# A change to a kernel

A Trainium2 kernel in raw Bass. Each change is traced through the code before it is run; then its result is given, and at the end why.

## The inputs

From the reference program:

~~~python
D_MODEL = 1024
BATCH = 1
SEQ = 512
DEPTH = 1
CTX_LEN = 256
GRID_W = 64
EPS = 1e-6
NEG_INF = -1e30
GDN_HEADS = 4
GDN_DK = 128
GDN_DV = 128
GDN_QKV = GDN_HEADS * (2 * GDN_DK + GDN_DV)
GDN_WIDTH = GDN_HEADS * GDN_DV
SHORT_CONV = 5
CHUNK = 64
ATT_HEADS = 8
ATT_KV_HEADS = 2
ATT_GROUP = ATT_HEADS // ATT_KV_HEADS
ATT_HD = 64
ATT_WIDTH = ATT_HEADS * ATT_HD
ATT_KV_WIDTH = ATT_KV_HEADS * ATT_HD
WINDOW = 128
ATT_BLOCK = 128
ROPE_BASE = 10000.0
AXIS_DIM = ATT_HD // 2
STATE_SIZES = (GDN_QKV, 2 * GDN_HEADS, 2 * GDN_HEADS, ATT_KV_WIDTH, ATT_KV_WIDTH)
REST_SIZES = (GDN_WIDTH, ATT_WIDTH, ATT_WIDTH, D_MODEL, D_MODEL)
N_STATE = GDN_QKV + 4 * GDN_HEADS + 2 * ATT_KV_WIDTH
N_IN = N_STATE + GDN_WIDTH + 2 * ATT_WIDTH + 2 * D_MODEL
DEPTH_2 = 2
PLE_DIM = 256
D_MIX = D_MODEL
MLA_HEADS = 8
MLA_NOPE = 64
MLA_ROPE = 32
MLA_V = 64
Q_LORA = 256
KV_LORA = 128
DIL_HEADS = 8
DIL_HEAD_DIM = 64
DIL_CONFIGS = ((128, 1), (512, 4), (2048, 16))
D_FF = 2816
NEG = -1e30
def setup_inputs(seed=0):
    out = dict(first_inputs(seed))
    for name, value in second_inputs(seed + 1).items():
        if name != "x":
            out[name + "_2"] = value
    return out
def setup_inputs(seed=0):
    import zlib
    import numpy as np
    out = dict(_drawn_inputs(seed))
    spreads = {}
    factors = {'ctx': 2.717,
     'norm_w': 8.0,
     'b_mod': 5.661,
     'a_log': 2.91,
     'gdn_norm_w': 26.702,
     'q_norm_w': 8.0,
     'k_norm_w': 8.0,
     'sink': 8.0,
     'q_norm_2': 58.76,
     'kv_norm_2': 29.912,
     'group_out_norm_2': 26.24,
     'norm_gains_2': 5.724}
    for name, (base, spread) in spreads.items():
        noise = np.random.default_rng([zlib.crc32(name.encode()), seed]).standard_normal(out[name].shape)
        drawn = base * np.exp(spread * noise) if base else spread * noise
        out[name] = jnp.asarray(drawn.astype(out[name].dtype))
    for name, factor in factors.items():
        out[name] = (out[name] * factor).astype(out[name].dtype)
    return out
~~~

## The kernel

This version passes the check below. Parts that the changes do not touch are left out, as marked.

~~~python
import itertools
import math
from contextlib import ExitStack, contextmanager
import concourse.bass as bass
import numpy as np
from concourse import mybir
F32 = mybir.dt.float32
F32R = mybir.dt.float32r
I32 = mybir.dt.int32
ALU = mybir.AluOpType
ACT = mybir.ActivationFunctionType
AX = mybir.AxisListType.X
P = 128
D = 1024
KD = D // P
SEQ = 512
CTX = 256
TOK = SEQ + CTX
EPS = 1e-6
NEG = -1e30
HEADS = 4
# ... lines 22 to 33 left out
HD = 64
GK = 8
RAW = 4
HALF = SEQ // 2
SMALL = {}
def _small(*fields):
    at = 0
    for name, width in fields:
# ... lines 42 to 56 left out
        self.sem, self.base = sem, base
# ... lines 58 to 62 left out
        self.kit, self.at = kit, kit.space + unit * self.UNIT
    def __call__(self, name, shape, dtype=F32):
# ... lines 65 to 68 left out
class Kit:
    SEMS = 39
    def __init__(self, nc, ctx, dram):
# ... lines 72 to 81 left out
        self.w_used = ctx.enter_context(nc.semaphore("w_used"))
        sb = lambda n, s, d=F32: ctx.enter_context(nc.sbuf_tensor(n, s, d))
# ... lines 84 to 86 left out
        self.pairs = [ctx.enter_context(nc.psum_tensor(f"pair{i}", [P, 1024], F32)) for i in range(4)]
# ... lines 88 to 92 left out
    def par(self, name, a=0, b=None):
        at, width = SMALL[name]
        return self.small[:, at + a:at + (width if b is None else b)]
    def square(self, name):
        return self.squares[:, SQUARES.index(name), :]
# ... lines 98 to 138 left out
        last = eng.activation(self.w_hi[:, g % self.split].rearrange("p k n -> p (k n)")[:, c], self.w_raw[:, slot, c], ACT.Copy)
# ... lines 140 to 145 left out
        last = eng.tensor_tensor(self.w_lo[:, g % self.split].rearrange("p k n -> p (k n)")[:, c], self.w_raw[:, g % RAW, c],
                                 self.w_hi[:, g % self.split].rearrange("p k n -> p (k n)")[:, c].bitcast(F32), ALU.subtract)
# ... lines 148 to 180 left out
    def __init__(self, kit, sem, buf, src, tiles, gain, rstd, hi, lo, shift=None, offset=None):
        self.buf, self.src, self.tiles, self.gain, self.rstd, self.offset = buf, src, tiles, gain, rstd, offset
# ... lines 183 to 185 left out
        last = self.tiles if last is None else last
# ... lines 187 to 211 left out
        last = self.tiles if last is None else last
# ... lines 213 to 220 left out
class Entry:
# ... lines 222 to 227 left out
        self.kit, self.g0, self.gain, self.delta_gain, self.leave = kit, g0, gain, delta_gain, leave
# ... lines 229 to 238 left out
    def dve_tiles(self, dve, makes, inverse_at):
        kit, x = self.kit, self.kit.residual
        def scale(n):
# ... lines 242 to 282 left out
    def act_root(self, act, half):
        act.wait_ge(*self.folded(half + 1))
        act.activation(self.kit.rstd[:, cols(half)], self.kit.banks[self.SUM_BANK[half]][:, HALF:], ACT.Sqrt,
                       scale=1.0 / (32 * D), bias=self.kit.eps[:, 0:1]).then_inc(self.rooted.sem, 1)
# ... lines 287 to 301 left out
        kit, (half, t) = self.kit, divmod(n, KD)
# ... lines 303 to 307 left out
        last = matmul3(pe, kit.banks[self.FIRST_BANKS[m]][:, c], kit.w_tile(self.g0 + m, t),
                       (self.hi[:, t, c], self.lo[:, t, c]), t == 0, t == KD - 1)
# ... lines 310 to 329 left out
        kit, leave = self.kit, self.leave
# ... lines 331 to 361 left out
        kit, leave = self.kit, self.leave
# ... lines 363 to 373 left out
class Exit:
# ... lines 375 to 377 left out
        self.kit, self.factor, self.ends, self.full = kit, factor, ends, KD - len(ends)
# ... lines 379 to 393 left out
    def act_root(self, act, half):
        act.wait_ge(*self.out_summed(half + 1))
        act.activation(self.kit.rstd[:, cols(half)], self.kit.banks[self.SUM_BANK][:, cols(half)], ACT.Sqrt,
                       scale=1.0 / (D * self.factor ** 2),
# ... lines 398 to 427 left out
    at = (layer * NORMS + norm) * KD
# ... lines 429 to 431 left out
        self.kit, self.delta_gain, self.leave = kit, delta_gain, leave
# ... lines 433 to 455 left out
        kit, x = self.kit, self.kit.residual
# ... lines 457 to 500 left out
def beside_gemm(eng, make, g0, k_tiles, tiles, body, beside_first=None, beside_second=None):
# ... lines 502 to 516 left out
def fetch_ahead(kit, sp, g0, granules):
    for g in range(g0 + RAW, g0 + RAW + granules):
        kit.w_fetch(sp, g)
# ... lines 520 to 522 left out
        self.kit, self.pos_int, self.pos, self.ang, self.turns, self.half = kit, pos_int, pos, ang, turns, half
# ... lines 524 to 536 left out
        kit, step, n = self.kit, self.step, 0
# ... lines 538 to 575 left out
def spread_columns(kit, pe, columns, blocks, bank=1):
    for b in range(blocks):
        last = pe.matmul(kit.banks[bank][:, b * P:(b + 1) * P], columns[:, b:b + 1].to_broadcast([P, P]),
                         kit.square("ident"), start=True, stop=True)
# ... lines 580 to 582 left out
        self.kit, self.src, self.width, self.blocks, self.bank = kit, src, width, width // P, bank
# ... lines 584 to 623 left out
        self.kit, self.g0, self.parts, self.bank, self.rows, self.pair = kit, g0, parts, bank, rows, turned_pair
        self.in_rows, self.turned, self.biased = sem(name + "_in_rows"), sem(name + "_turned"), sem(name + "_biased")
        self.granules = KD * parts
    def pe_granule(self, pe, n):
        kit, g = self.kit, self.g0 + n
# ... lines 629 to 655 left out
def opening(kit, ctx_in, rstd_x, rstd_ctx, rstd_columns, spare, scaled_x):
    g0 = kit.take(16)
    q, k, v, qb, zb = spare
    with ExitStack() as ctx:
        sb = lambda n, s, d=F32: ctx.enter_context(kit.nc.sbuf_tensor(n, s, d))
        rows, mod = sb("mod_rows", [P, 2, 256]), sb("mod", [P, 2, KD, 2])
        roots, ctx_columns = sb("scale_roots", [P, 2, 4]), sb("ctx_columns", [P, 4])
        with stage(kit) as (block, sem):
            small_loaded, squares_loaded, pos_loaded = sem("small_loaded"), sem("squares_loaded"), sem("pos_loaded")
            cleared, c_ready = sem("cleared"), sem("c_ready")
# ... lines 666 to 748 left out
def project_state(kit, h_x, h_ctx, q, k, v, plain, normed, spare):
    nc, g0 = kit.nc, kit.granule
# ... lines 751 to 753 left out
    with ExitStack() as ctx:
        with stage(kit) as (block, sem):
            drained, cleared = sem("drained"), sem("cleared")
# ... lines 757 to 795 left out
            def _(act):
                def silu(t):
# ... lines 798 to 801 left out
                    else:
                        dst = (k if t < 2 * HEADS else v)[:, t % HEADS]
                        act.activation(dst[:, 0:SEQ], c[:, 0:SEQ], ACT.Silu)
                        act.activation(dst[:, SEQ:TOK], c[:, SEQ + 4:SEQ + 4 + CTX], ACT.Silu).then_inc(silu_done, 1)
                def body(t):
                    act.wait_ge(kit.w_used, g0 + t + 1)
                    x_bank, c_bank = banks(t)
                    if t < QKV_TILES:
                        if t == 0:
                            act.wait_ge(cleared, 1)
                        if t >= 2:
                            act.wait_ge(conv_ready, t - 1)
                        act.activation(padded[:, t % 2, 2:2 + SEQ], x_bank[:, :], ACT.Copy).then_inc(padded_ready, 1)
                        if t >= HEADS:
                            act.activation(padded[:, t % 2, SEQ + 6:SEQ + 6 + CTX], c_bank[:, 0:CTX],
                                           ACT.Copy).then_inc(padded_ready, 1)
# ... lines 818 to 821 left out
                    else:
                        dst = plain[t - QKV_TILES]
                        act.activation(dst[:, 0:SEQ], x_bank[:, :], ACT.Copy)
                        act.activation(dst[:, SEQ:TOK], c_bank[:, 0:CTX], ACT.Copy).then_inc(drained, 1)
# ... lines 826 to 839 left out
            def _(dve):
                def body(t):
# ... lines 842 to 846 left out
                    width = SEQ if t < HEADS else SEQ + 4 + CTX
                    taps = kit.par("conv_w", t * TAPS, (t + 1) * TAPS)
                    src, dst = padded[:, t % 2], conv[:, t % 2, 0:width]
                    dve.tensor_scalar(dst, src[:, 0:width], taps[:, 0:1], None, ALU.mult).then_inc(tap_done, 1)
                    for j in range(1, TAPS):
                        dve.wait_ge(tap_done, t * (TAPS - 1) + j)
                        tap = dve.scalar_tensor_tensor(dst, src[:, j:j + width], taps[:, j:j + 1], dst,
# ... lines 854 to 861 left out
                        of_ctx.dve_part(dve, 3 * t, min(3 * t + 3, KD))
                    body(t)
# ... lines 864 to 870 stand in the diff
    g0 = kit.take(TILES + KD)
    gain_q, gain_k = kit.par("q_norm_w"), kit.par("k_norm_w")
    halves = ((0, SEQ), (SEQ, TOK))
    items = ([(ka[:, a:b], 2, gain_k) for a, b in halves] + [(q[:, t], 1, P ** -0.5) for t in range(HEADS)]
             + [(k[:, t, a:b], 1, 1.0) for t in range(HEADS) for a, b in halves] + [(qb[:, t], 2, gain_q) for t in range(4)])
    width = [src.shape[-1] for src, _, _ in items]
# ... lines 877 to 880 left out
    first_row = lambda i: (i - batches[batch(i)][0]) * items[i][1]
    SIDE = ["a0", "a1", "v0", "v1", "v2", "v3", "v4", "v5", "ka", "k0", "k1", "k2", "k3", "q0", "q1", "k4", "k5", "q2", "q3"]
    with ExitStack() as ctx:
        sb = lambda n, s: ctx.enter_context(kit.nc.sbuf_tensor("hg_" + n, s, F32))
# ... lines 885 to 888 left out
        by_cos, by_sin = v[:, 0:2, 0:SEQ], v[:, 2:4, 0:SEQ]
        with stage(kit) as (block, sem):
            selected = sem("selected")
            drained, turned, side_read, k_copied = sem("drained"), sem("turned"), sem("side_read"), sem("k_copied")
# ... lines 893 to 898 stand in the diff
                sem("g_ready"), sem("g_summed"), sem("sums_copied"), sem("rest_ready"), sem("exp_g_ready"),
                sem("beta_ready"), sem("ends_ready"))
            modulated = Modulation(kit, sem, "mod", g0 + TILES, 1, 2, rows, kit.pairs[3])
# ... lines 902 to 904 left out
            spread_bank = lambda i: kit.banks[6 + i % 2][:, 0:width[i]]
            rope_src = [ka[:, 0:SEQ]] + [qb[:, t] for t in range(4)]
            rope_item, rope_name = [0, 14, 15, 16, 17], ["ka", "q0", "q1", "q2", "q3"]
            by_chunk = lambda x: x.rearrange("p (c n) -> p c n", n=8)
            flat = lambda x: x.rearrange("p d c h -> p (d c h)")
            over_chunks = lambda x: x[:, None, :].to_broadcast([P, NCH, 8])
            @block.sync
# ... lines 912 to 922 stand in the diff
                    pool.wait_ge(scaled, rope_item[r] + 1)
# ... lines 924 to 929 stand in the diff
            def _(pe):
                ident = kit.square("ident")
# ... lines 932 to 942 left out
                def early_tokens():
                    for c in range(4):
                        last = pe.transpose(side_bank("a0")[:, c * P:(c + 1) * P], va_t[:, c * P:(c + 1) * P], ident)
                    last.then_inc(turned, 1)
# ... lines 947 to 951 left out
                    last.then_inc(turned, 1)
                def tokens(src, name):
# ... lines 954 to 958 left out
                    last.then_inc(turned, 1)
# ... lines 960 to 980 left out
                def swap(r):
                    bank = side_free(rope_name[r])
                    pe.wait_ge(scaled, rope_item[r] + 1)
                    pe.matmul(bank, kit.square("swap_16"), rope_src[r], start=True, stop=True).then_inc(turned, 1)
# ... lines 985 to 1032 left out
                for n in range(KD):
# ... lines 1034 to 1052 left out
                    if n == 3:
                        pe.wait_ge(drained, TILES)
# ... lines 1055 to 1058 left out
            def _(act):
                def square_items(first, last):
                    for i in range(first, last):
                        if i >= 4:
                            act.wait_ge(summed, i - 3)
                        act.activation(squares[:, i % 4, 0:width[i]], items[i][0], ACT.Square).then_inc(squared, 1)
# ... lines 1065 to 1071 left out
                def drain(t):
                    act.wait_ge(kit.w_used, g0 + t + 1)
                    if t < 4:
                        act.activation(qb[:, t], kit.banks[t % RING], ACT.Copy).then_inc(drained, 1)
                    else:
                        act.activation(zb[:, t - 4], kit.banks[t % RING], ACT.Silu).then_inc(drained, 1)
                def copy_k(c):
                    name = f"k{c}"
                    act.wait_ge(turned, side_turned(name))
                    act.activation(k_tok[:, c].rearrange("p h n -> p (h n)"), side_bank(name), ACT.Copy).then_inc(k_copied, 1)
                kit.w_make_hi(act, g0)
                kit.w_make_hi(act, g0 + 1)
                act.wait_ge(turned, 2)
                square_items(0, 6)
                roots(0, HD)
                for t in range(1, TILES):
# ... lines 1088 to 1096 left out
                    if t == 3:
# ... lines 1098 to 1100 left out
                        act.activation(rate[:, :], kit.par("a_log"), ACT.Exp).then_inc(rate_ready, 1)
                        act.wait_ge(mag_ready, 1)
                        act.activation(e[:, :], mag[:, :], ACT.Exp, scale=-1.0).then_inc(exp_ready, 1)
# ... lines 1104 to 1110 left out
                        copy_k(1)
                    if t == 7:
# ... lines 1113 to 1120 stand in the diff
                act.activation(flat(exp_last), kit.banks[0][:, 0:48], ACT.Exp)
                modulated.act_rows(act)
            @block.vector
            def _(dve):
# ... lines 1125 to 1129 left out
                def copy_v(c):
                    name = f"v{c}"
                    dve.wait_ge(turned, side_turned(name))
# ... lines 1133 to 1136 left out
                def scale(i):
                    src, _, gain = items[i]
                    dve.wait_ge(spread, i + 1)
                    dve.scalar_tensor_tensor(src, src, gain, spread_bank(i), ALU.mult, ALU.mult).then_inc(scaled, 1)
                def rotate(r):
                    dve.wait_ge(turned, side_turned(rope_name[r]))
                    if r == 0:
                        dve.wait_ge(loaded, 16 * len(loads))
                    if r >= 2:
                        dve.wait_ge(rotated, r - 1)
# ... lines 1147 to 1159 stand in the diff
                dve.memset(single[:, 11:12], 1.0).then_inc(selected, 1)
                dve.memset(paired[0:HD, 6:7], 1.0)
                dve.memset(paired[HD:P, 7:8], 1.0).then_inc(selected, 1)
                dve.wait_ge(turned, 1)
                dve.tensor_copy(va[:, 0:4].rearrange("p c n -> p (c n)"), side_bank("a0")).then_inc(side_read, 1)
                dve.wait_ge(turned, 2)
# ... lines 1166 to 1174 left out
                for t in range(1, TILES):
# ... lines 1176 to 1210 left out
                    if t == 6:
# ... lines 1212 to 1217 left out
                        scale(14)
                        scale(15)
                scale(16)
# ... lines 1221 to 1226 stand in the diff
                dve.wait_ge(ends_ready, 1)
                dve.tensor_tensor(rest[:, :], kit.banks[0][:, 0:48], flat(big_g), ALU.subtract).then_inc(rest_ready, 1)
                dve.wait_ge(exp_g_ready, 1)
                dve.wait_ge(beta_ready, 2)
                dve.tensor_tensor(flat(beta_exp_g), flat(exp_g), flat(beta), ALU.mult)
# ... lines 1232 to 1245 stand in the diff
            scored, masked, peaked, sunk = sem("scored"), sem("masked"), sem("peaked"), sem("sunk")
            exped, turned, copied, summed, inverted, stored = (sem("exped"), sem("turned"), sem("copied"),
# ... lines 1248 to 1250 left out
            def _(pe):
                def score(i):
# ... lines 1253 to 1260 stand in the diff
                    if i >= 1:
# ... lines 1262 to 1268 stand in the diff
                    pe.wait_ge(copied, i + 1)
                    if job >= 2:
                        pe.wait_ge(stored, job - 1)
                    v = items[i]["values"]
                    for b in range(len(v)):
                        last = pe.matmul(out_bank(job)[:, 0:HD], p_turned[:, i % 2, b * P:(b + 1) * P], v[b],
                                         start=(b == 0), stop=(b == len(v) - 1))
                    last.then_inc(summed, 1)
                def features(f):
                    job = turned_by(f) - 1
                    pe.wait_ge(stored, max(job - 1, done_by(per * f + per - 1)))
                    for b in range(4):
# ... lines 1281 to 1297 stand in the diff
            def _(dve):
# ... lines 1299 to 1308 stand in the diff
                    dve.tensor_scalar(neg_peak[:, i % 4:i % 4 + 1], peak[:, i % 4:i % 4 + 1], floor, -1.0, ALU.max,
                                      ALU.mult).then_inc(peaked, 1)
                def invert(i):
                    dve.wait_ge(exped, i + 1)
                    if i >= 4:
                        dve.wait_ge(stored, done_by(i - 4))
                    dve.reciprocal(inv[:, i % 4:i % 4 + 1], total[:, i % 4:i % 4 + 1]).then_inc(inverted, 1)
                def store(i):
# ... lines 1317 to 1319 left out
                    dve.tensor_scalar(items[i]["out"], out_bank(job)[:, 0:HD], inv[:, i % 4:i % 4 + 1], None,
                                      ALU.mult).then_inc(stored, 1)
                def gate(f):
# ... lines 1323 to 1334 stand in the diff
                            gate(w // per - 1)
                gate(3)
# ... lines 1337 to 1356 stand in the diff
                    act.wait_ge(turned, i + 1)
                    if i >= 2:
# ... lines 1359 to 1367 stand in the diff
    beta, big_g = gate_cols[0], gate_cols[1]
    nc = kit.nc
    H, STEPS = 64, LEVELS - 1
    with ExitStack() as ctx:
        sb = lambda n, s: ctx.enter_context(nc.sbuf_tensor("inv_" + n, s, F32))
        low, near, x_mat = sb("low", [P, 2, 512]), sb("near", [P, 2, 512]), sb("x", [P, 2, 4 * H])
        a_mat, a_far, b_mat = sb("a", [P, 2, 2, 4 * H]), sb("a_far", [P, 2, 4 * H]), sb("b", [P, 2, 2, 4 * H])
        u_mat, t_mat, beta_far = sb("u", [P, 2, 2, 4 * H]), sb("t", [P, 2, 2, 4 * H]), sb("beta_far", [P, NCH, HEADS])
        heads = lambda x: x.rearrange("p (h n) -> p h n", h=HEADS)
        column = lambda x, width: x[:, :, None].to_broadcast([P, HEADS, width])
        square = lambda x: x[:, None, :].to_broadcast([P, HEADS, x.shape[1]])
        head_slices = [slice(h * P, (h + 1) * P) for h in range(HEADS)]
        small_slices = [slice(h * H, (h + 1) * H) for h in range(HEADS)]
        ident = kit.square("ident")
# ... lines 1382 to 1385 left out
        with stage(kit) as (block, sem):
# ... lines 1387 to 1399 left out
            def _(pe):
# ... lines 1401 to 1438 left out
                def blocks(out, stationary, moving):
# ... lines 1440 to 1549 left out
            def _(act):
# ... lines 1551 to 1588 left out
                for c in range(NCH):
# ... lines 1590 to 1604 left out
                    for d in DIRECTIONS:
                        act.wait_ge(u_summed[d], STEPS * (c + 1))
                        rows, columns = far_out[d], far_in[d]
                        act.activation(heads(inverse[:, d, c])[rows, :, columns], heads(bank[6 + d][:, 0:4 * H])[rows], ACT.Copy,
                                       scale=-1.0).then_inc(placed[d], 1)
# ... lines 1610 to 1648 left out
def delta_scan(kit, k, k_tok, v_tok, gate_cols, inverse, attend, q_dec, o):
    beta, _, _, beta_exp_g, exp_rest, exp_last = gate_cols
    order = ((4, 5, 0, 1, 2, 3), (5, 4, 3, 2, 1, 0))
    with ExitStack() as ctx:
        sb = lambda n, s: ctx.enter_context(kit.nc.sbuf_tensor("scan_" + n, s, F32))
# ... lines 1654 to 1657 left out
        heads = lambda x: x.rearrange("p (h n) -> p h n", h=HEADS)
# ... lines 1659 to 1780 left out
def closing(kit, o, yb, rstd_columns):
    GATES, RING, OUT = 20, 6, KD
    PAIRS = (3, 1, 2, 0)
    g0 = kit.take(GATES + KD + OUT)
    g1 = g0 + GATES
    g2 = g1 + KD
    with ExitStack() as ctx:
        sb = lambda n, s, d=F32: ctx.enter_context(kit.nc.sbuf_tensor(n, s, d))
# ... lines 1789 to 1795 left out
        with stage(kit) as (block, sem):
# ... lines 1797 to 1910 left out
            def _(dve):
# ... lines 1912 to 1917 left out
                def merge(u):
# ... lines 1919 to 1931 left out
                    dve.tensor_tensor(y_lo[:, u], y[:, u % 2], y_hi[:, u].bitcast(F32), ALU.subtract).then_inc(y_rested, 1)
# ... lines 1933 to 1935 left out
                for t in range(GATES):
# ... lines 1937 to 1939 left out
                    if 6 <= t < 10:
                        i = t - 6
                        dve.wait_ge(b_rounded, i + 1)
                        dve.tensor_tensor(yb_lo[:, i], yb[:, i], yb_hi[:, i].bitcast(F32), ALU.subtract).then_inc(b_rested, 1)
# ... lines 1944 to 1950 left out
                    if 11 <= t < 19 and t % 2 == 1:
                        i = (t - 11) // 2
                        dve.wait_ge(a_rounded, i + 1)
                        dve.tensor_tensor(ya_lo[:, i], gated[:, i % 2], ya_hi[:, i].bitcast(F32),
                                          ALU.subtract).then_inc(a_rested, 1)
# ... lines 1956 to 1966 left out
def first_block(kit):
    nc = kit.nc
    dram = kit.dram
    with ExitStack() as outer:
        ob = lambda n, s, d=F32: outer.enter_context(nc.sbuf_tensor(n, s, d))
# ... lines 1972 to 1974 left out
        with ExitStack() as state:
            sb = lambda n, s, d=F32: state.enter_context(nc.sbuf_tensor(n, s, d))
            q, k = sb("q", [P, HEADS, SEQ]), sb("k", [P, HEADS, TOK])
# ... lines 1978 to 1980 left out
            g = sb("g", [P, 2, NCH, HEADS])
            with ExitStack() as attn:
# ... lines 1983 to 1991 stand in the diff
                    h_hi = pb("h_hi", [P, KD, SEQ], F32R)
                    h_lo_at = -(-nc.sbuf_base // 64) * 64
# ... lines 1994 to 1999 stand in the diff
                    ctx_hi = nc.alloc_sbuf_tensor_at("ctx_hi", [P, KD, CTX], F32R, offset=q_wide_at + 4 * SEQ * 4)
                    scaled_x = lambda t: x_scaled[:, t]
                    opening(kit, ctx_in, rstd_x, rstd_ctx, rstd_columns, (q, k, v, qb, zb), scaled_x)
                    with ExitStack() as early:
                        ctx_lo = early.enter_context(nc.sbuf_tensor("ctx_lo", [P, KD, CTX], F32R))
# ... lines 2005 to 2007 left out
                                    normed_h(kit, sem, ctx_buf, ctx_in, CTX, 1, rstd_ctx, *h_ctx, 0))
                        in_two = [x[:, :, :, :].rearrange("p c h n -> p (c h n)")[:, 0:2 * CONV_W].rearrange(
# ... lines 2010 to 2018 stand in the diff
                        lane = slice(HD * (h // 4), HD * (h // 4) + HD)
                        for n in range(4):
# ... lines 2021 to 2030 stand in the diff
            inverse, attend, q_dec = (sb("inverse", [P, 2, NCH, 512]), sb("attend", [P, 2, XCH, 512]),
                                      sb("q_dec", [P, 2, XCH, 512]))
            with ExitStack() as masks:
                levels = masks.enter_context(nc.sbuf_tensor("levels", [P, 2, LEVELS, P // 2], F32))
# ... lines 2035 to 2037 left out
def shifted_h(kit, sem, buf, scaled, who, h_hi, h_lo):
    return Normed(kit, sem, buf, scaled, KD, lambda t: kit.gain[:, t, who:who + 1], None, lambda t: h_hi[:, t],
                  lambda t: h_lo[:, t], offset=lambda t: kit.shift[:, t, who:who + 1])
def normed_h(kit, sem, buf, src, width, who, rstd, h_hi, h_lo, at):
    return Normed(kit, sem, buf, lambda t: src[:, t], KD, lambda t: kit.gain[:, t, who:who + 1], lambda t: rstd[:, 0:width],
# ... lines 2043 to 2049 left out
        self.kit, self.g0 = kit, kit.take(self.GRANULES)
# ... lines 2051 to 2069 left out
        kit, (hi, lo) = self.kit, self.kit.h
# ... lines 2071 to 2113 left out
        kit, g0, g1 = self.kit, self.g0, self.g1
# ... lines 2115 to 2140 left out
        kit, g0, g1 = self.kit, self.g0, self.g1
# ... lines 2142 to 2178 left out
class Mixer:
    TILES, UPS, ITEMS = 12, 14, 64
# ... lines 2181 to 2190 left out
        self.kit, self.layer, self.b, self.made, self.leave = kit, layer, b, leave.makes, leave
        self.g0, self.u0, self.v0, self.o0 = kit.take(self.TILES), kit.take(3), kit.take(4), kit.take(KD)
# ... lines 2193 to 2201 left out
        self.cos_done, self.sin_done, self.rope_added = (mark(n, self.ROPES) for n in ("cos_done", "sin_done", "rope_added"))
# ... lines 2203 to 2205 left out
        self.scored, self.masked, self.exped, self.turned, self.copied, self.weighed, self.inverted, self.stored = (
            mark(n, self.ITEMS) for n in ("scored", "masked", "exped", "turned", "copied", "weighed", "item_inverted", "stored"))
# ... lines 2208 to 2217 left out
        self.items = [(kind, h, n) for kind in range(2) for h, n in order]
# ... lines 2219 to 2230 left out
    def rope_job(self, r):
# ... lines 2232 to 2237 left out
        if r in (6, 7):
            heads = [(slice(32 * i, 32 * i + 32), b["qh"][HD:HD + 32, 4 * (r - 6) + i]) for i in range(4)]
# ... lines 2240 to 2248 left out
        for at in range(*(HD, HD + 32, rows) if r == 0 else (0, P, rows)):
# ... lines 2250 to 2262 left out
        kit, b = self.kit, self.b
# ... lines 2264 to 2266 left out
        sp.dma_start(b["mask"][:, :, :], kit.dram["layer_masks"]).then_inc(self.loaded.sem, 16)
# ... lines 2268 to 2276 left out
        kit, b = self.kit, self.b
# ... lines 2278 to 2286 left out
            pool.tensor_tensor(b["by_cos"][:, r % 2], src, b["cos_sin"][:, table], ALU.mult).then_inc(self.cos_done.sem, 1)
# ... lines 2288 to 2295 left out
    def pe(self, pe):
        kit, b, h = self.kit, self.b, self.kit.h
        g0, u0, v0, o0 = self.g0, self.u0, self.v0, self.o0
        ident = kit.square("ident")
# ... lines 2300 to 2349 left out
        def score(i):
            kind, head, _ = self.items[i]
# ... lines 2352 to 2380 left out
        def weigh(i):
            _, _, v, _, w, head = self.item(i)
# ... lines 2383 to 2463 left out
    def act(self, act):
        kit, b, g0, o0 = self.kit, self.b, self.g0, self.o0
# ... lines 2466 to 2514 left out
        def copy(i):
            w = self.item(i)[4]
            act.wait_ge(*self.turned(i + 1))
            if i >= 3:
                act.wait_ge(*self.weighed(i - 2))
            act.activation(b["probs_t"][:, i % 3, 0:w], kit.banks[4 + i % 2][:, 0:w], ACT.Copy).then_inc(self.copied.sem, 1)
        def square(kind, c):
            act.activation(b["group_sq"][:, :], b[("o_lat", "o_dil")[kind]][:, c], ACT.Square,
                           accum_out=b["m_total"][:, 4 * kind + c:4 * kind + c + 1]).then_inc(self.m_squared.sem, 1)
        def root(kind):
            act.wait_ge(*self.m_squared(4 * (kind + 1)))
            act.activation(b["m_root"][:, 4 * kind:4 * kind + 4], b["m_total"][:, 4 * kind:4 * kind + 4], ACT.Sqrt,
                           scale=1.0 / 512, bias=kit.eps[:, 0:1]).then_inc(self.m_rooted.sem, 1)
# ... lines 2528 to 2563 left out
    def dve(self, dve):
        kit, b, g0, o0 = self.kit, self.b, self.g0, self.o0
        hi, lo = kit.h
        group = lambda m: kit.par("group_norm", self.layer * KD + m, self.layer * KD + m + 1)
        def rope(r):
# ... lines 2569 to 2574 left out
            by_cos, by_sin = b["by_cos"][:, r % 2], b["by_sin"][:, r % 2]
# ... lines 2576 to 2579 left out
            turned = slice(HD, HD + 32) if r == 0 else slice(0, P)
# ... lines 2581 to 2628 left out
        def mask(i):
# ... lines 2630 to 2634 left out
            dve.tensor_tensor_reduce(b["scores"][:, i % 3, 0:w], self.score_bank(i)[:, 0:w], b["mask"][:, kind, 512 - w:512],
                                     -((HD + 32) ** -0.5, HD ** -0.5)[kind], -NEG, ALU.add, ALU.min,
                                     b["peak"][:, i % 4:i % 4 + 1]).then_inc(self.masked.sem, 1)
# ... lines 2638 to 2650 left out
        def scale(kind, c):
# ... lines 2652 to 2693 left out
class GatedExit(Exit):
# ... lines 2695 to 2697 left out
        super().__init__(kit, 1, [(t, lambda half, t=t: kit.delta[:, t, cols(half)], lambda half, t=t: ple.gated(
            t + 1 + 2 * half)) for t in (KD - 2, KD - 1)])
# ... lines 2700 to 2706 left out
    def act_root(self, act, half):
# ... lines 2708 to 2710 left out
        act.activation(self.root_columns(half), self.kit.banks[self.SUM_BANK][:, 2 * half:2 * half + 2], ACT.Sqrt,
                       scale=1.0 / D, bias=self.kit.eps[:, 0:1]).then_inc(self.out_rooted.sem, 1)
# ... lines 2713 to 2747 left out
        self.kit, self.before, self.e0, self.emb, self.sig = kit, before, kit.take(3), emb, sig
        self.g0, self.full = kit.take(KD), KD - 2
# ... lines 2750 to 2762 left out
        kit, (hi, lo), e0, g0 = self.kit, self.kit.h, self.e0, self.g0
# ... lines 2764 to 2828 left out
        kit, e0, g0, entry, leave = self.kit, self.e0, self.g0, self.entry, self.before.exit
# ... lines 2830 to 2883 left out
        kit, c = self.kit, cols(half)
# ... lines 2885 to 2897 left out
        kit, e0, g0, entry, leave = self.kit, self.e0, self.g0, self.entry, self.before.exit
# ... lines 2899 to 2923 left out
SPACE_UNITS = 92
def layer_buffers(kit):
    kit.delta = Room(kit, DELTA_UNIT)("delta", [P, KD, SEQ])
# ... lines 2927 to 2951 left out
def program(nc, dram):
    with ExitStack() as ctx:
        kit = Kit(nc, ctx, dram)
        with ExitStack() as first:
            sb = lambda n, s, d=F32: first.enter_context(nc.sbuf_tensor(n, s, d))
# ... lines 2957 to 2959 left out
        with ExitStack() as layers:
            kit.space = -(-nc.sbuf_base // 64) * 64
            layers.enter_context(nc.sbuf_tensor("layers_space", [P, SPACE_UNITS * SEQ + 80], F32))
# ... lines 2963 to 3111 left out
~~~

## The check

Each version is built for the chip and then run in the instruction-level simulator with its race detector on. The run must end, and the outputs must be finite and agree with the reference within bounds. A version can fail by a data race, a semaphore race, a deadlock, NaN or inf, wrong values, a read of memory that it has not written, or a refusal by the build. The simulator fills memory that was never written with NaN and refuses most reads of bytes that still belong to an earlier tile.

## Change 1, to the kernel above

~~~diff
--- before.py
+++ after.py
@@ -864,7 +864,7 @@
 def heads_and_gates(kit, h, raw, tokens, heads, tables, loads, gate_cols, g):
     q, k, v, gates_t, va_t, ka, squares = raw
     v_tok, k_tok, gates, va = tokens
-    qb, zb, q_wide = heads
+    qb, qb_r, zb, q_stack, k_twice, k_low = heads
     cos, sin = tables
     beta, big_g, exp_g, beta_exp_g, exp_rest, exp_last = gate_cols
     TILES, RING, SUMS = 8, 3, 5
@@ -893,6 +893,8 @@
             squared, summed, rooted, inverted = sem("squared"), sem("summed"), sem("rooted"), sem("inverted")
             spread, scaled, cleared, loaded = sem("spread"), sem("scaled"), sem("cleared"), sem("loaded")
             cos_done, sin_done, rotated = sem("cos_done"), sem("sin_done"), sem("rotated")
+            q_rounded, q_rested, k_rounded, stacked = sem("q_rounded"), sem("q_rested"), sem("k_rounded"), sem("stacked")
+            lanes = (slice(0, HD), slice(HD, P))
             shifted, mag_ready, exp_ready, ln_ready, step, rate_ready = (
                 sem("shifted"), sem("mag_ready"), sem("exp_ready"), sem("ln_ready"), sem("step"), sem("rate_ready"))
             g_ready, g_summed, sums_copied, rest_ready, exp_g_ready, beta_ready, ends_ready = (
@@ -912,11 +914,20 @@
             def _(sp):
                 for dst, src in loads:
                     sp.dma_start(dst, src).then_inc(loaded, 16)
-                fetch_ahead(kit, sp, g0, TILES + KD)
+                fetch_ahead(kit, sp, g0, TILES + KD - RAW)
+                sp.wait_ge(k_rounded, 1)
+                for lane in range(2):
+                    sp.dma_start(k_twice[lanes[1 - lane], lane].bitcast(F32), k_twice[lanes[lane], lane].bitcast(F32)).then_inc(stacked, 16)
+                for t in range(4):
+                    sp.wait_ge(q_rested, t + 1)
+                    for lane in range(2):
+                        sp.dma_start(q_stack[lanes[1 - lane], t + 4 * lane].bitcast(F32),
+                                     qb_r[lanes[lane], t].bitcast(F32)).then_inc(stacked, 16)
+                fetch_ahead(kit, sp, g0 + TILES + KD - RAW, RAW)
                 sp.wait_ge(loaded, 16 * len(loads))
+                sp.wait_ge(stacked, 16 * 10)
             @block.gpsimd
             def _(pool):
-                pool.memset(q_wide[:, :, :], 0.0).then_inc(cleared, 1)
                 pool.wait_ge(loaded, 16 * len(loads))
                 pool.wait_ge(turned, side_turned("v5"))
                 for r in range(5):
@@ -924,6 +935,12 @@
                     if r >= 2:
                         pool.wait_ge(rotated, r - 1)
                     pool.tensor_tensor(by_cos[:, r % 2], rope_src[r], cos, ALU.mult).then_inc(cos_done, 1)
+                pool.wait_ge(kit.w_used, g0 + TILES)
+                pool.wait_ge(cos_done, 5)
+                for lane in range(2):
+                    if lane:
+                        pool.wait_ge(cleared, lane)
+                    pool.memset(k_low[lanes[1 - lane], lane].bitcast(F32), 0.0).then_inc(cleared, 1)
                 for n in range(g0 + TILES, g0 + TILES + KD):
                     kit.w_pass(pool, n)
             @block.tensor
@@ -1113,8 +1130,17 @@
                         copy_k(2)
                         copy_k(3)
                 drain(TILES - 1)
+                act.wait_ge(rotated, 1)
+                for lane in range(2):
+                    last = act.activation(k_twice[lanes[lane], lane], ka[lanes[lane], :], ACT.Copy)
+                last.then_inc(k_rounded, 1)
                 copy_k(4)
                 copy_k(5)
+                for t in range(4):
+                    act.wait_ge(rotated, t + 2)
+                    for lane in range(2):
+                        last = act.activation(q_stack[lanes[lane], t + 4 * lane], qb[lanes[lane], t], ACT.Copy)
+                    last.then_inc(q_rounded, 1)
                 act.wait_ge(rest_ready, 1)
                 act.activation(flat(exp_g), flat(big_g), ACT.Exp).then_inc(exp_g_ready, 1)
                 act.activation(flat(exp_rest), rest[:, :], ACT.Exp)
@@ -1147,13 +1173,18 @@
                     dve.tensor_tensor(by_sin[:, r % 2], side_bank(rope_name[r]), sin, ALU.mult).then_inc(sin_done, 1)
                     dve.wait_ge(sin_done, r + 1)
                     dve.wait_ge(cos_done, r + 1)
-                    if r == 0:
-                        dve.tensor_tensor(ka[:, 0:SEQ], by_cos[:, 0], by_sin[:, 0], ALU.add).then_inc(rotated, 1)
-                    else:
-                        dve.wait_ge(cleared, 1)
-                        dve.tensor_tensor(q_wide[0:HD, r - 1], by_cos[0:HD, r % 2], by_sin[0:HD, r % 2], ALU.add)
-                        dve.tensor_tensor(q_wide[HD:P, r + 3], by_cos[HD:P, r % 2], by_sin[HD:P, r % 2],
-                                          ALU.add).then_inc(rotated, 1)
+                    dve.tensor_tensor(rope_src[r], by_cos[:, r % 2], by_sin[:, r % 2], ALU.add).then_inc(rotated, 1)
+                def rest_k():
+                    dve.wait_ge(k_rounded, 1)
+                    for lane in range(2):
+                        dve.tensor_tensor(k_low[lanes[lane], lane], ka[lanes[lane], :], k_twice[lanes[lane], lane].bitcast(F32),
+                                          ALU.subtract)
+                def rest_q(t):
+                    dve.wait_ge(q_rounded, t + 1)
+                    for lane in range(2):
+                        last = dve.tensor_tensor(qb_r[lanes[lane], t], qb[lanes[lane], t],
+                                                 q_stack[lanes[lane], t + 4 * lane].bitcast(F32), ALU.subtract)
+                    last.then_inc(q_rested, 1)
                 dve.memset(single[:, :], 0.0).then_inc(selected, 1)
                 dve.memset(paired[:, :], 0.0).then_inc(selected, 1)
                 dve.wait_ge(selected, 2)
@@ -1221,6 +1252,11 @@
                 scale(17)
                 for r in range(1, 5):
                     rotate(r)
+                    if r == 2:
+                        rest_k()
+                    if r >= 2:
+                        rest_q(r - 2)
+                rest_q(3)
                 dve.wait_ge(g_summed, 1)
                 dve.tensor_copy(flat(big_g), kit.banks[SUMS][:, 0:48]).then_inc(sums_copied, 1)
                 dve.wait_ge(sums_copied, 1)
@@ -1232,14 +1268,14 @@
                 modulated.dve_biased(dve, mod, 2)
                 dve.tensor_copy(kit.gate[:, :], mod[:, 0, :, 0])
 def window_attention(kit, items, o_tok, times, dst):
-    n, ahead, lag = len(items), 2, 1
+    n, ahead, slots, lag = len(items), 2, 3, 2
     per = n // 4
     widest = max(it["width"] for it in items)
     done_by = lambda i: i + 1 + sum(i >= per * f + per + 2 for f in range(3))
     turned_by = lambda f: done_by(min(per * f + per + 1, n - 1)) + 1
     with ExitStack() as ctx:
         sb = lambda m, s: ctx.enter_context(kit.nc.sbuf_tensor("window_" + m, s, F32))
-        s_buf, p_buf, p_turned = sb("scores", [P, ahead, 1 + widest]), sb("probs", [P, ahead, 1 + widest]), sb(
+        s_buf, p_buf, p_turned = sb("scores", [P, slots, 1 + widest]), sb("probs", [P, slots, 1 + widest]), sb(
             "probs_t", [P, 2, widest])
         peak, neg_peak, total, inv = sb("peak", [P, 4]), sb("neg_peak", [P, 4]), sb("total", [P, 4]), sb("inv", [P, 4])
         with stage(kit) as (block, sem):
@@ -1253,8 +1289,10 @@
                     if i >= ahead:
                         pe.wait_ge(masked, i - ahead + 1)
                     it = items[i]
-                    for k, at in it["pieces"]:
-                        last = pe.matmul(kit.pairs[i % 2][:, at:at + k.shape[-1]], it["q"], k, start=True, stop=True)
+                    for (twice, low), at in it["pieces"]:
+                        out = kit.pairs[i % 2][:, at:at + low.shape[-1]]
+                        pe.matmul(out, it["q"], twice, start=True, stop=False)
+                        last = pe.matmul(out, it["q"], low, start=False, stop=True)
                     last.then_inc(scored, 1)
                 def turn(i):
                     pe.wait_ge(exped, i + 1)
@@ -1262,7 +1300,7 @@
                         pe.wait_ge(copied, i)
                     for b in range(len(items[i]["values"])):
                         last = pe.transpose(kit.pairs[2][:, b * P:(b + 1) * P],
-                                            p_buf[:, i % ahead, 1 + b * P:1 + (b + 1) * P], kit.square("ident"))
+                                            p_buf[:, i % slots, 1 + b * P:1 + (b + 1) * P], kit.square("ident"))
                     last.then_inc(turned, 1)
                 def weigh(i):
                     job = done_by(i) - 1
@@ -1281,17 +1319,17 @@
                         last = pe.transpose(out_bank(job)[:, b * P:(b + 1) * P], o_tok[:, b, f * P:(f + 1) * P],
                                             kit.square("ident"))
                     last.then_inc(summed, 1)
-                for i in range(n + lag + 2):
+                for i in range(n + lag + 1):
                     if i < n:
                         score(i)
                     if lag <= i < n + lag:
                         turn(i - lag)
-                    w = i - lag - 2
+                    w = i - lag - 1
                     if w >= 0:
                         weigh(w)
                         if w % per == 1 and w > per:
                             features(w // per - 1)
-                    if i >= n:
+                    if i > n:
                         idle_products(kit, pe, 5, 2)
                 features(3)
             @block.vector
@@ -1299,10 +1337,10 @@
                 def mask(i):
                     it = items[i]
                     dve.wait_ge(scored, i + 1)
-                    if i >= ahead:
-                        dve.wait_ge(exped, i - ahead + 1)
+                    if i >= slots:
+                        dve.wait_ge(exped, i - slots + 1)
                     w = it["width"]
-                    dve.tensor_tensor_reduce(s_buf[:, i % ahead, 1:1 + w], kit.pairs[i % 2][:, 0:w], it["mask"], it["scale"],
+                    dve.tensor_tensor_reduce(s_buf[:, i % slots, 1:1 + w], kit.pairs[i % 2][:, 0:w], it["mask"], it["scale"],
                                              NEG, ALU.add, ALU.max, peak[:, i % 4:i % 4 + 1]).then_inc(masked, 1)
                     dve.wait_ge(masked, i + 1)
                     floor = kit.par("sink", it["head"], it["head"] + 1)
@@ -1323,12 +1361,12 @@
                     job = turned_by(f) - 1
                     dve.wait_ge(summed, job + 1)
                     dve.tensor_tensor(dst[:, f], out_bank(job), times[:, f], ALU.mult).then_inc(stored, 1)
-                for i in range(n + ahead + 2):
+                for i in range(n + lag + 2):
                     if i < n:
                         mask(i)
-                    if ahead - 1 <= i < n + ahead - 1:
-                        invert(i - ahead + 1)
-                    w = i - ahead - 2
+                    if lag <= i < n + lag:
+                        invert(i - lag)
+                    w = i - lag - 2
                     if w >= 0:
                         store(w)
                         if w % per == 1 and w > per:
@@ -1337,20 +1375,20 @@
             @block.gpsimd
             def _(pool):
                 for i, it in enumerate(items):
-                    if i >= ahead:
-                        pool.wait_ge(exped, i - ahead + 1)
-                    pool.tensor_copy(s_buf[:, i % ahead, 0:1], kit.par("sink", it["head"], it["head"] + 1)).then_inc(sunk, 1)
+                    if i >= slots:
+                        pool.wait_ge(exped, i - slots + 1)
+                    pool.tensor_copy(s_buf[:, i % slots, 0:1], kit.par("sink", it["head"], it["head"] + 1)).then_inc(sunk, 1)
             @block.scalar
             def _(act):
                 def exp(i):
                     act.wait_ge(peaked, i + 1)
                     act.wait_ge(sunk, i + 1)
-                    if i >= ahead:
-                        act.wait_ge(turned, i - ahead + 1)
+                    if i >= slots:
+                        act.wait_ge(turned, i - slots + 1)
                     if i >= 4:
                         act.wait_ge(inverted, i - 3)
                     w = items[i]["width"]
-                    act.activation(p_buf[:, i % ahead, 0:1 + w], s_buf[:, i % ahead, 0:1 + w], ACT.Exp,
+                    act.activation(p_buf[:, i % slots, 0:1 + w], s_buf[:, i % slots, 0:1 + w], ACT.Exp,
                                    bias=neg_peak[:, i % 4:i % 4 + 1],
                                    accum_out=total[:, i % 4:i % 4 + 1]).then_inc(exped, 1)
                 def copy(i):
@@ -1359,9 +1397,9 @@
                         act.wait_ge(summed, done_by(i - 2))
                     w = items[i]["width"]
                     act.activation(p_turned[:, i % 2, 0:w], kit.pairs[2][:, 0:w], ACT.Copy).then_inc(copied, 1)
-                for i in range(n + ahead):
-                    if i >= ahead:
-                        copy(i - ahead)
+                for i in range(n + lag):
+                    if i >= lag:
+                        copy(i - lag)
                     if i < n:
                         exp(i)
 def delta_inverse(kit, q, k, gate_cols, levels, inverse, attend, q_dec):
@@ -1983,9 +2021,14 @@
                 ab = lambda n, s, d=F32: attn.enter_context(nc.sbuf_tensor(n, s, d))
                 v = ab("v", [P, HEADS, TOK])
                 ka, va = ab("ka", [P, TOK]), ab("va", [P, NCH, P])
+                qb_at = -(-nc.sbuf_base // 64) * 64
                 qb, zb = ab("qb", [P, 4, SEQ]), ab("zb", [P, 4, SEQ])
                 q_wide_at = -(-nc.sbuf_base // 64) * 64
                 q_wide = ab("q_wide", [P, 8, SEQ])
+                q_stack = nc.alloc_sbuf_tensor_at("q_stack", [P, 8, SEQ], F32R, offset=q_wide_at)
+                k_stack_at = -(-nc.sbuf_base // 64) * 64
+                k_twice = nc.alloc_sbuf_tensor_at("k_twice", [P, 2, TOK], F32R, offset=k_stack_at)
+                k_low = nc.alloc_sbuf_tensor_at("k_low", [P, 2, TOK], F32R, offset=k_stack_at + 2 * TOK * 4)
                 cos, sin, mask = o[:, 0], o[:, 1], o[:, 2:4].rearrange("p a n -> p (a n)")[:, 0:7 * P]
                 with ExitStack() as proj:
                     pb = lambda n, s, d=F32: proj.enter_context(nc.sbuf_tensor(n, s, d))
@@ -1994,6 +2037,7 @@
                     h_lo = pb("h_lo", [P, KD, SEQ], F32R)
                     x_scaled = nc.alloc_sbuf_tensor_at("x_scaled", [P, KD, SEQ], F32, offset=h_lo_at)
                     spare = yb[:, :, :].rearrange("p a n -> p (a n)")
+                    qb_r = nc.alloc_sbuf_tensor_at("qb_r", [P, 4, SEQ], F32R, offset=qb_at)
                     gates_t, va_t, rstd_x = spare[:, 0:TOK], spare[:, TOK:2 * TOK], spare[:, 2 * TOK:2 * TOK + SEQ]
                     x_buf, ctx_buf, rstd_ctx = (o[:, 0:2], o[:, 2].rearrange("p (a n) -> p a n", a=2), o[:, 3, 0:CTX])
                     ctx_in = q_wide[:, 0:4].rearrange("p a n -> p (a n)").rearrange("p (k n) -> p k n", k=KD)
@@ -2010,9 +2054,10 @@
                             "p (a n) -> p a n", a=2) for x in (v_tok, k_tok)]
                         project_state(kit, h_x, h_ctx, q, k, v, (gates_t, ka, va_t), normed, in_two)
                     heads_and_gates(kit, (h_hi, h_lo), (q, k, v, gates_t, va_t, ka, yb), (v_tok, k_tok, gates, va),
-                                    (qb, zb, q_wide), (cos, sin),
+                                    (qb, qb_r, zb, q_stack, k_twice, k_low), (cos, sin),
                                     [(cos, dram["axial"][0]), (sin, dram["axial"][1]), (mask, dram["window_mask"])], cols, g)
                 with ExitStack() as heads_ctx:
+                    heads_ctx.enter_context(nc.sbuf_tensor("k_stack", [P, 4, TOK], F32R))
                     o_tok = heads_ctx.enter_context(nc.sbuf_tensor("o_tok", [P, 4, 512], F32))
                     items = []
                     for h in range(8):
@@ -2021,10 +2066,10 @@
                             lo_b, hi_b = max(n - 1, 0), min(n + 2, 4)
                             window, context = list(range(lo_b, hi_b)), [4, 5]
                             blocks, at = (window + context, 3) if n == 0 else (context + window, 0)
-                            pieces = [(ka[:, b * P:(b + len(blocks[j:j + 2])) * P], j * P)
+                            pieces = [([x[:, h // 4, b * P:(b + len(blocks[j:j + 2])) * P] for x in (k_twice, k_low)], j * P)
                                       for j, b in enumerate(blocks) if j % 2 == 0]
                             items.append(dict(
-                                head=h, q=q_wide[:, h, n * P:(n + 1) * P], width=len(blocks) * P, scale=HD ** -0.5,
+                                head=h, q=q_stack[:, h, n * P:(n + 1) * P], width=len(blocks) * P, scale=HD ** -0.5,
                                 pieces=pieces, values=[va[:, b, lane] for b in blocks],
                                 mask=mask[:, at * P:(at + len(blocks)) * P], out=o_tok[:, n, h * HD:(h + 1) * HD]))
                     window_attention(kit, items, o_tok, zb, yb)
~~~

### Trace

1. Diff, in order.
   - `heads` now carries `qb_r`, `q_stack`, `k_twice`, `k_low`.
   - Four new semaphores: `q_rounded`, `q_rested`, `k_rounded`, `stacked`.
   - SP: the fetch is split 12 + 4, with ten SBUF-to-SBUF DMAs between.
   - Pool: the `q_wide` memset goes; two `k_low` memsets come in before `w_pass`.
   - ACT: copies into `k_twice` and `q_stack`.
   - DVE: `rotate` works in place; `rest_k` and `rest_q` are added.
   - Window: `slots` = 3, `lag` = 2, two-matmul scores.
   - Allocation: aliases at `qb_at`, `q_wide_at`, `k_stack_at`; `k_stack` reserved in `heads_ctx`.

2. Aliases. `k_twice` and `k_low` take 2·768·4 = 6144 bytes each, 12288 together, from `k_stack_at`. `h_hi` is the next sbuf allocation there, at 2048 bytes per k-tile, so they lie on its tiles 0 to 5. Can PE still be reading `h_hi`? ACT writes `k_twice` after `drain(TILES - 1)`, whose wait is `w_used >= g0 + 8`. Pool waits for `kit.w_used, g0 + TILES` itself. `rest_k` and the SP copies come behind `k_rounded`, so they inherit ACT's wait. The eight later granules belong to `Modulation`, which is not handed `h`. The overlay is ordered.

3. `q_stack` lies on `q_wide`, whose old contents (`ctx_in`, `ctx_hi`) served earlier stages; the old code zeroed that buffer at this stage's start, so nothing in it was still needed. `qb_r` lies on `qb`, from the same 64-byte rounding that `q_wide_at` uses. The actual allocator alignment is not shown.

4. In-place `rotate`, r = 1. It writes `qb[:, 0]`. Readers of the old value are Pool's cos product (`cos_done >= 2`) and the PE swap (`turned`, waited before the sin product). Both waits precede the add, and `sin_done` covers the DVE's own product. `rotated` still gets five increments. The lost `wait_ge(cleared, 1)` guarded only the removed memset.

5. Rounding of k. ACT waits for `rotated >= 1`, then reads all of `ka`, 768 columns. Are context columns 512 to 767 scaled by then? `scale(1)` does that on DVE, and its position against `rotate(0)` falls in omitted lines. The visible scales run in index order and item 1 is in the first batch squared by `square_items(0, 6)`, so nothing printed shows it late.

6. Rounding of q, t = 0: `rotated >= 2` means `rotate(1)` is done. ACT writes `q_stack[0:64, 0]` and `q_stack[64:128, 4]`; the second copy increments `q_rounded`. The Trainium skill calls ScalarE and VectorE strict FIFO queues, so the final increment follows the first copy's work. `rest_q(0)` then subtracts in place at identical addresses, and both inputs start in one quadrant (0 or 2). SP waits for `q_rested >= 1` and copies the remainder to the opposite partitions of the same head slot. For t = 3, ACT needs `rotated >= 5`, and `rest_q(3)` follows `rotate(4)`.

7. Coverage. `k_twice`: own lane by ACT, other lane by DMA. `k_low`: own lane by `rest_k`, other lane by memset, on disjoint partitions. `q_stack`: one half by ACT, the other by DMA. Each byte has a writer before the window stage. SP waits for `stacked >= 160`, and 2 + 8 DMAs give exactly 160. Only the full total is waited on, which is what the DMA completion rule of the Trainium skill requires. Source and destination are both bitcast to F32, so no cast on HWDGE.

8. Could the new waits close a cycle? `rest_k` sits after `rotate(2)`. ACT supplies `k_rounded` from `drain(7)` and `rotated >= 1`. `rest_q(0)` also needs ACT past `copy_k(4)` and `copy_k(5)`; PE turns k4 and k5 after q0 and q1, which `rotate(1)` and `rotate(2)` have read. q2 and q3 come later in `SIDE`. Pool's r = 4 needs `rotated >= 3`, reached before `rest_k`, so Pool gets to the memsets without the remainders. The weights for the eight granules then proceed. SP's first call fetches up to g0 + 15; the four deferred granules, g0 + 16 to g0 + 19, belong to later work. No cycle in the printed lines.

9. Semaphores. Declarations visible in the stage total 5 + 4 + 4 + 3 + 4 + 6 + 7 = 33, with three more in `Modulation`: 36 against `SEMS = 39`. Lines 902 to 904 are not visible. The margin holds on the visible names.

10. Scores. For head h, `q_stack[:, h]` has rounded q on its lane and the remainder on the other. Against `k_twice[:, h // 4]` this yields (q_hi + q_lo)·k_hi; against `k_low`, whose other lane is zero, q_hi·k_lo. Both operands are F32R. Does a later piece's `start=True` in the same bank damage an earlier sum? It clears bits, not data, and each piece's two matmuls finish adjacent to each other. Pieces at 0, 256 and 512 stay inside a bank each.

11. Window slots. `mask(i)` waits for `exped >= i - 2`, so exp(i - 3) has left slot i % 3. `exp(i)` waits for `turned >= i - 2`, freeing `p_buf`. `peak` and `total` keep four slots, with `inverted >= i - 3` guarding `total`.

12. Window progress at i = 12, n = 32, per = 8. PE: score(12) needs masked 11; turn(10) needs exped 11 and copied 10; weigh(9); features(0) needs stored 9. DVE's store(8) is in trip 12 behind mask(12), which needs score(12), issued earlier in the same PE trip. ACT trip 10 gives exp(10) and trip 11 gives copy(9), both from earlier turns. PE trip 13: weigh(10) is job 11 and needs stored 10, from store(9) in DVE trip 13, after score(13). The last: weigh(31) at i = 34, inside `range(35)`; store(31) at 35, inside `range(36)`; copy(31) at 33, inside `range(34)`. All drain.

13. Tail: `idle_products(kit, pe, 5, 2)` may write bank 5, half of `pairs[2]`. Item 30 is 640 wide and spills into bank 5. Idling starts at i = 33, after turn(31) has waited for `copied >= 31`, so copy(30) has finished; item 31 is 512 wide and stays in bank 4. The moved bound `i > n` matches the larger lag.

14. Space: `k_stack` adds 12288 bytes, the two enlarged buffers 641·4·2 = 5128, in a scope where the 32 KiB of `h_hi` and `h_lo` is free again. No full total can be formed.

15. Weighing: no fault on the printed lines. The riskiest access is writing k over `h_hi` while projections run, closed by `drain(TILES - 1)` and `pool.wait_ge(kit.w_used, g0 + TILES)`. What remains is the hidden place of `scale(1)`, the exact alias addresses, and builder rules on F32R operands written through F32 views. The forecast is a pass.

Verdict before the run: it passes the check (chance of passing: 81 in 100).

### Result

The version failed with a semaphore race.

~~~text
SemaphoreRace: Pool (I-2455) clears semaphore 111:set0_11 from 2 to 0 but is not ordered after these increments of it, which may then land after it:
  Pool (I-1660) (incremented it to 2)
~~~

## Trying a fix

The message says that Pool's I-2455 resets set0_11 from 2 to 0, with Pool's own increment I-1660, the one to 2, still unordered before it. Counted from `selected` as 0, the stage's declarations put `cleared` at 11. The change gives it two increments, one per `k_low` memset. The only wait is `pool.wait_ge(cleared, lane)` for lane 1, which covers the first; the change also removed `dve.wait_ge(cleared, 1)`. Nothing waits for 2, and Pool's program order is not completion, so the second increment may land after the reset. A wait for 2 is needed; on Pool after the loop it is closest to both memset and reset. The other new counts, `k_rounded` 1, `q_rounded` 4, `q_rested` 4 and `stacked` 160, are each waited for in full.

~~~diff
--- before.py
+++ after.py
@@ -942,4 +942,5 @@
                         pool.wait_ge(cleared, lane)
                     pool.memset(k_low[lanes[1 - lane], lane].bitcast(F32), 0.0).then_inc(cleared, 1)
+                pool.wait_ge(cleared, 2)
                 for n in range(g0 + TILES, g0 + TILES + KD):
                     kit.w_pass(pool, n)
~~~

Pool issues both memsets before the new wait, so it needs no other engine and cannot close a cycle. It orders the second memset and its increment before everything Pool does later, the reset of `cleared` included. No semaphore or space is added. The remaining risk is a fault behind the first one: the alias addresses, the hidden place of `scale(1)`, or the window stage with three slots. A pass is likelier than not. Chance of passing: 80 in 100.

The patched version passed the check.

The run confirms that one wait for `cleared` at 2 is enough for the check; the patched version was not run on a chip. The patch cures the fault: Pool now observes the second memset's completion before the reset. It keeps the whole change.

## Why change 1 failed

The deciding rule comes from the message: a clear must be ordered after every earlier increment of its semaphore. The Trainium skill's PSUM page gives the ground: engine-attached increments fire on completion, and the sequencer waits only for dispatch. Before the change, the single increment was observed by the DVE wait in `rotate`. Harm on a chip is not run and unclear, because eight `w_pass` calls stand between the memset and the stage's end.

The trace in hindsight. Step 7 is where the question was missed: it lists "other lane by memset, on disjoint partitions" and concludes "Each byte has a writer before the window stage." Both statements hold, but a writer is not yet a wait for that writer's end. The same step did check that SP waits for all 160 of `stacked`, but it put no such question to `cleared`.

Step 4 said the lost wait "guarded only the removed memset". That wait was also the only printed one that observed the final value of `cleared`, and the semaphore survived the edit with new increments. Step 15's "no fault on the printed lines" was false: the second increment without a wait stands in the printed Pool loop, and that step's list of what remains does not name it.

Listing each semaphore's last value against its highest wait would have shown the gap. Step 9 counted semaphores but not their final values.

The other recounted figures hold: 33 declared names, 5128 bytes, and the window's trips 12 and 13.

To carry over. When a change adds increments to a semaphore or removes a wait on it, compare its final count with the largest value any engine waits for before the stage clears it. Where the count is larger, something else must order the last increment before the clear, or the clear races with it. For an increment attached to a compute instruction, such as a memset, a same-engine clear later in the queue does not stand in for that wait.
